# A change to a kernel

A Trainium2 kernel in raw Bass. Each change is traced through the code before it is run; then its result is given, and at the end why.

## The inputs

From the reference program:

~~~python
D_MODEL = 1024
BATCH = 1
SEQ = 256
DEPTH = 2
HEAD_DIM = 64
N_A_LAYERS = DEPTH // 2
N_B_LAYERS = DEPTH - N_A_LAYERS
MEM_LEN = 256
MEM_HEADS = 4
MEM_W = MEM_HEADS * HEAD_DIM
CONV_W = D_MODEL - MEM_W
CONV_K = 31
NSA_HEADS = (D_MODEL - MEM_W) // HEAD_DIM
NSA_W = NSA_HEADS * HEAD_DIM
NSA_KV_GROUPS = 2
HEADS_PER_GROUP = NSA_HEADS // NSA_KV_GROUPS
CMP_L = 32
CMP_STRIDE = 16
CMP_HID = 256
SEL_L = 64
N_SEL = 16
WIN = 512
Q_BLOCK = 128
D_FF = 4 * D_MODEL
KV_W = 6 * NSA_KV_GROUPS * HEAD_DIM
A_IN_W = 2 * CONV_W + MEM_W
B_IN_W = NSA_W + MEM_W + 3 * NSA_HEADS
DEPTH_2 = 1
SB_HEADS = 8
SB_HEAD_DIM = 64
MLA_HEADS = 8
QK_NOPE_DIM = 64
QK_ROPE_DIM = 32
V_HEAD_DIM = 64
Q_LORA_RANK = 256
KV_LORA_RANK = 128
SB_WIDTH = SB_HEADS * SB_HEAD_DIM
MLA_WIDTH = MLA_HEADS * V_HEAD_DIM
D_MIX = SB_WIDTH + MLA_WIDTH
IN_COLS = 3 * SB_WIDTH + Q_LORA_RANK + KV_LORA_RANK + QK_ROPE_DIM
D_FF_2 = 2816
CONV_WIDTH = 3
PLE_DIM = 256
ROPE_THETA = 10000.0
NORM_EPS = 1e-6
def setup_inputs(seed=0):
    out = dict(first_inputs(seed))
    for name, value in second_inputs(seed + 1).items():
        if name != "x":
            out[name + "_2"] = value
    return out
def setup_inputs(seed=0):
    import zlib
    import numpy as np
    out = dict(_drawn_inputs(seed))
    spreads = {}
    factors = {'mem_norm_g': 6.416,
     'mem_q_norm_g': 8.0,
     'mem_k_norm_g': 8.0,
     'a_b_glu': 8.0,
     'a_dw_b': 4.307,
     'a_ln_b': 8.0,
     'b_gate_b': 35.692,
     'b_q_norm_g': 6.946,
     'k_norm_g': 7.826,
     'cmp_pe_k': 8.0,
     'cmp_pe_v': 3.367,
     'g_q_lat_2': 8.0,
     'g_kv_lat_2': 3.636,
     'g_grp_sb_2': 12.443,
     'g_grp_mla_2': 11.003,
     'g_post_mix_2': 2.67,
     'conv_b_2': 8.0,
     'g_post_ffn_2': 2.979,
     'g_ple_gate_2': 7.978,
     'b_ple_gate_2': 64.0,
     'g_post_ple_2': 3.126}
    for name, (base, spread) in spreads.items():
        noise = np.random.default_rng([zlib.crc32(name.encode()), seed]).standard_normal(out[name].shape)
        drawn = base * np.exp(spread * noise) if base else spread * noise
        out[name] = __import__('jax').numpy.asarray(drawn.astype(out[name].dtype))
    for name, factor in factors.items():
        out[name] = (out[name] * factor).astype(out[name].dtype)
    return out
~~~

## The kernel

This version passes the check below. Parts that the changes do not touch are left out, as marked.

~~~python
import math
from contextlib import ExitStack
import numpy as np
import concourse.bass as bass
from concourse import mybir
F32 = mybir.dt.float32
F32R = mybir.dt.float32r
BF16 = mybir.dt.bfloat16
I32 = mybir.dt.int32
ALU = mybir.AluOpType
ACT = mybir.ActivationFunctionType
X_AXIS = mybir.AxisListType.X
SEQ = 256
KD = 8
TT = SEQ // 128
# ... lines 16 to 20 left out
MLP_CHUNKS = (8, 8, 8, 8)
UP_CHUNKS = (8, 8, 6)
# ... lines 23 to 28 stand in the diff
ROUNDER = 1.5 * 2.0 ** 23
SIN_LIMIT = 3.1415925
def pi_parts(value):
    parts = []
    for bits in (8, 8):
        scale = 2.0 ** (bits - math.floor(math.log2(value)))
# ... lines 35 to 39 left out
    def add(name, rows, columns, width=256, first=0, column=0):
# ... lines 41 to 74 left out
WEIGHT_BLOCKS = weight_blocks()
NBLOCKS = len(WEIGHT_BLOCKS)
DIRECT = ("cmp_k", "cmp_v", "gates", "q_up", "kv_up", "ple")
# ... lines 78 to 90 stand in the diff
for _name, _width in CONSTS:
    CONST_AT[_name] = (NCONST, _width)
# ... lines 93 to 96 left out
        self.branch, self.tt, self.heads, self.outs = branch, tt, heads, outs
        self.group, self.first, self.last = group, first, last
        self.keys = SEQ if branch == "mem" else 128 * (tt + 1)
# ... lines 100 to 102 left out
        self.keys = 128 * (tt + 1)
        self.heads = [(g, j, branch) for g, j in members for branch in range(2)]
# ... lines 105 to 107 left out
        self.first, self.last = odd == 0, odd == 1
# ... lines 109 to 111 left out
PT_RING = 6
CMP_TRANSPOSED = 5
def group_units():
    units, bursts = [], []
# ... lines 116 to 126 left out
NSA_UNITS, NSA_BURSTS = group_units()
def attention_units(kind):
    units = []
    def group(branch, tt, runs, base):
        for n, heads in enumerate(runs):
            units.append(Unit(branch, tt, heads, [h - base for h in heads], (kind, branch, tt, base),
                              n == 0, n == len(runs) - 1))
    if kind in ("mem0", "mem1"):
# ... lines 135 to 137 left out
        units = NSA_UNITS
# ... lines 139 to 143 left out
ATTENTIONS = ("mem0", "mem1", "nsa", "mla")
UNITS = {kind: attention_units(kind) for kind in ATTENTIONS}
FIRST_UNIT = {}
_n = 0
for _kind in ATTENTIONS:
    FIRST_UNIT[_kind] = _n
    _n += len(UNITS[_kind])
STAT_COL = {}
# ... lines 152 to 154 left out
        STAT_COL[_kind, _u] = _n
        _n += len(_unit.heads)
NSTAT = _n
# ... lines 158 to 161 left out
def psum_tiles():
    out = []
    def linear(stage, n, first=0):
        out.extend((stage, t) for t in range(first, first + n) if psum_of(stage, t) == (stage, t))
    def normed(name, stage, n):
        linear(stage, 2)
        linear(f"{name}.stat", 1)
# ... lines 169 to 182 stand in the diff
                linear(f"{name}.stat", 1)
                linear(f"{name}.bc", 1)
# ... lines 185 to 197 left out
    linear("mem.bc", 1)
# ... lines 199 to 216 stand in the diff
    linear("ks.stat", 1)
# ... lines 218 to 306 left out
    for kind in ("mem0", "mem1"):
# ... lines 308 to 315 left out
WEIGHT_TILES = []
# ... lines 317 to 321 left out
WEIGHTS_OF = {tile: w for w, (_, _, tile) in enumerate(WEIGHT_TILES)}
# ... lines 323 to 338 left out
def build(nc, x_in, mem_in, p_in, pos_in, consts_in, weights_in, out):
    ctx = ExitStack()
    with ctx:
# ... lines 342 to 344 left out
        def sem(name):
            if name not in semaphores:
                semaphores[name] = ctx.enter_context(nc.semaphore(name.replace(".", "_")))
            return semaphores[name]
        def flatten(t):
            return t[:, :, :].rearrange("p a b -> p (a b)")
# ... lines 351 to 353 left out
        with nc.sbuf_tensor("value_hi", [128, 2, 4, 192], F32R) as value_hi:
            pass
        act32 = sb("act32", [128, KD, SEQ])
        act_parts = sb("act_parts", [128, 2, KD, SEQ], F32R)
        act_hi, act_lo = (act_parts[:, part, :, :] for part in range(2))
        split_hi = sb("split_hi", [128, SPLIT, 1024], F32R)
        split_lo = sb("split_lo", [128, SPLIT, 1024], F32R)
        with nc.sbuf_tensor("mlp_parts", [128, 2, KD, SEQ], F32R) as mlp_parts:
            mlp_hi, mlp_lo = (mlp_parts[:, part, :, :] for part in range(2))
        with nc.sbuf_tensor("query_stack", [128, 12, SEQ], F32R) as query_stack:
# ... lines 364 to 366 left out
        sq = sb("sq", [128, KD, SEQ])
# ... lines 368 to 373 stand in the diff
            pass
        with nc.sbuf_tensor("keep_lo", [128, 4, 384], F32R) as keep_lo:
            pass
        otok = sb("otok", [128, TT, 768])
        with nc.sbuf_tensor("decays", [128, 5, 384], F32) as decays:
# ... lines 379 to 389 left out
        unused_roots = sb("unused_roots", [128, 16])
        negmax = sb("negmax", [128, NSTAT])
        rowmax = sb("rowmax", [128, NSTAT])
        rowsum = sb("rowsum", [128, NSTAT])
        rowinv = sb("rowinv", [128, 16])
        with nc.sbuf_tensor("vbd_hi", [128, 2, 384], F32R) as vbd_hi:
            pass
        tmp = sb("tmp", [128, 2, 512])
        with nc.sbuf_tensor("cmppT_hi", [128, 4, 128], F32R) as cmppT_hi, nc.sbuf_tensor("cmppT_lo", [128, 4, 128], F32R) as cmppT_lo:
            pass
        tmp2 = sb("tmp2", [128, 2, 512])
# ... lines 401 to 403 left out
        cmpbias_b = sb("cmpbias_b", [128, 32], BF16)
        gate_tok = sb("gate_tok", [128, TT, 36])
        with nc.sbuf_tensor("hidden_parts", [128, 2, 2, KD, SEQ], F32R) as hidden_parts:
            hidden_hi, hidden_lo = (hidden_parts[:, part, :, :, :] for part in range(2))
        with nc.sbuf_tensor("pt_hi", [128, 512 * PT_RING], F32R) as pt_hi, \
                nc.sbuf_tensor("vbd_lo", [128, 2, 384], F32R) as vbd_lo, nc.sbuf_tensor("beside_vbd", [128, 256], F32), \
                nc.sbuf_tensor("pt_lo", [128, 512 * PT_RING], F32R) as pt_lo, nc.sbuf_tensor("kd_lo", [128, 1024], F32R) as kd_lo_:
            pass
        with nc.sbuf_tensor("gate_weights_hi", [128, KD * 36], F32R) as gate_weights_hi, \
                nc.sbuf_tensor("gate_weights_lo", [128, KD * 36], F32R) as gate_weights_lo:
            pass
        temps = sb("temps", [128, 4 * KD * SEQ])
        hid = temps[:, :]
# ... lines 417 to 422 stand in the diff
        cmph6 = hid[:, 2304:2304 + 384].rearrange("p (c g j n) -> p c g j n", c=2, g=2, j=6)
# ... lines 424 to 455 left out
        pT = sb("pT", [128, 2, SEQ])
        pos = sb("pos", [128, SEQ], I32)
        banks = [ctx.enter_context(nc.psum_tensor(f"bank{n}", [128, 512], F32)) for n in range(NPS)]
        obanks = [ctx.enter_context(nc.psum_tensor(f"obank{n}", [128, 512], F32)) for n in range(2)]
        def const(name, a=0, n=None):
            at, width = CONST_AT[name]
            return C[:, at + a:at + (width if n is None else a + n)]
# ... lines 463 to 499 left out
        def bank(*tile):
            return banks[TILE[tile] % NPS]
# ... lines 502 to 505 left out
        def wait_tile(eng, *tile):
            eng.wait_ge(sem("psum_ready"), TILE[tile] + 1)
        def emptied(*tile):
            return sem(f"bank_emptied{TILE[tile] % NPS}")
        def wait_emptied(eng, *tile):
            eng.wait_ge(emptied(*tile), TILE[tile] // NPS + 1)
# ... lines 512 to 519 left out
        def flat(ap):
            return ap.rearrange("p a b -> p (a b)")
        def bcast(ap, n):
            return ap.unsqueeze(2).to_broadcast([ap.shape[0], ap.shape[1], n])
        def rows(ap, n):
            return ap.unsqueeze(1).to_broadcast([ap.shape[0], n, ap.shape[1]])
# ... lines 526 to 532 left out
        def wait_inverted(eng, name):
            eng.wait_ge(sem("inverted"), inverted.index(name) + 1)
# ... lines 535 to 538 left out
        def _(sp_):
            def load(b):
# ... lines 541 to 547 stand in the diff
                    sp_.wait_ge(sem("x_in" if b == 1 else "consts_in"), 16)
                load(b)
            for t in range(0, KD, 2):
                sp_.wait_ge(sem("result"), t + 2)
                sp_.dma_start(out[:, SEQ * t:SEQ * t + 2 * SEQ], flat(x[:, t:t + 2, :])).then_inc(sem("stored"), 16)
            sp_.wait_ge(sem("stored"), 16 * (KD // 2))
        @block.tensor
        def _(pe):
            def take(*tile):
                n = TILE[tile]
                if n >= NPS:
                    pe.wait_ge(sem(f"bank_emptied{n % NPS}"), n // NPS)
                return banks[n % NPS]
# ... lines 561 to 563 left out
            def mm(dst, lhsT, rhs, start=True, stop=True):
                return nc.tensor.matmul(dst, lhsT, rhs, start=start, stop=stop)
            def ready(last):
                last.then_inc(sem("psum_ready"), 1)
# ... lines 568 to 589 left out
            def linear(stage, first, count, act, arriving=None, arrivals=KD):
                for t in range(first, first + count):
                    w, kts = split_tile(stage, t)
                    dst = take(stage, t)
                    for k in range(kts):
                        if arriving is not None and t == first and k < arrivals:
                            pe.wait_ge(sem(arriving), k + 1)
                        last = product(dst[:, 0:SEQ], [part[:, k, :] for part in w], [part[:, k, :] for part in act],
                                       k == 0, k == kts - 1)
                    ready(last)
# ... lines 600 to 616 left out
            def keep_busy(dst, n):
                for _ in range(n):
                    mm(dst[:, :], ident_b[:, :], rows(cbias_b[:, :], 4))
# ... lines 620 to 646 left out
            def head_stat(name, first=0):
                nt = HEAD_NORMS[name]
                pe.wait_ge(sem(f"{name}.squares"), 1)
                dst = take(f"{name}.stat", 0)
                for tt in range(TT):
                    for k in range(nt):
                        c = tt * 2 * nt + 2 * k
                        last = mm(dst[:, c:c + 2], sq[:, first + k, 128 * tt:128 * tt + 128], const("headsel"))
                ready(last)
# ... lines 656 to 668 left out
            def transpose(dst, src):
                k = src.shape[0]
                return nc.tensor.transpose(dst, src, const("ident")[0:k, 0:k])
# ... lines 672 to 691 left out
            def probs_transposed(kind, u, n):
                slot = (FIRST_UNIT[kind] + n) % 2
                wait_emptied(pe, kind, "S", n)
                dst = take(kind, "T", n)
                for i in range(len(u.heads) * u.keys // 128):
                    last = transpose(dst[:, 128 * i:128 * i + 128], probs[:, slot, 128 * i:128 * i + 128])
                ready(last)
            def outputs(kind, u, n):
# ... lines 700 to 705 left out
                for i, h in enumerate(u.heads):
                    for k in range(nk):
# ... lines 708 to 712 left out
                        c = 128 * (i * nk + k)
# ... lines 714 to 729 stand in the diff
                    for k in range(count):
# ... lines 731 to 733 left out
            def group_scores(n):
# ... lines 735 to 737 left out
                width = 2 * u.keys
                for i, (g, j) in enumerate(u.members):
                    both = dst[:, width * i:width * i + width].rearrange("p (b k) -> p b k", b=2)
                    for part in (kd_hi, kd_lo):
                        mm(both, query_stack[:, 6 * g + j, tok], part[:, :, g, 0:u.keys], part is kd_hi, False)
                    last = mm(both[:, :, 128 * u.tt:128 * u.tt + 128], ident_b[:, :], rows(cbias_b[:, :], 2), False, True)
# ... lines 744 to 750 stand in the diff
                    dst = take("cmp.S", tt)
# ... lines 752 to 832 left out
            def chunk_of(n):
                return [part[:, n % 2, :, :] for part in (hidden_hi, hidden_lo)]
# ... lines 835 to 853 left out
            def block_ready(name, r=0):
                b = BLOCK_AT[name, r, 0]
                pe.wait_ge(sem(f"weights_in{b % RING}"), 16 * (b // RING + 1))
                _, _, kts, _, width = WEIGHT_BLOCKS[b]
# ... lines 858 to 865 left out
            full_bcast("mem")
            linear("a_in", 8, 6, projected)
# ... lines 868 to 884 stand in the diff
                    dst = take(f"{kind}.oT", tt)
# ... lines 886 to 890 left out
            for tt in range(TT):
                wait_emptied(pe, "mem0.oT", tt)
            for t in range(SPLIT):
                w, _ = split_tile("out0", t)
# ... lines 895 to 912 stand in the diff
                    if t == 0:
                        pe.wait_ge(sem("mixed0.act"), k + 1)
# ... lines 915 to 920 left out
            pe.wait_ge(sem("more_consts_in"), 16)
# ... lines 922 to 1171 left out
        def _(act):
            own = [0]
            def settle(ins):
                own[0] += 1
                ins.then_inc(sem("scalar_step"), 1)
                act.wait_ge(sem("scalar_step"), own[0])
            def do(dst, src, func, bias=0.0, scale=1.0, **more):
                return nc.scalar.activation(dst, src, func, bias=bias, scale=scale, **more)
            def copy(dst, src, scale=1.0):
                return nc.scalar.activation(dst, src, ACT.Copy, scale=scale)
            def root(name, n, dim):
                wait_tile(act, f"{name}.stat", 0)
                c = RC[name]
                do(smalls[:, c:c + n], bank(f"{name}.stat", 0)[:, 0:n], ACT.Sqrt, const("eps6"), 1.0 / dim)\
                    .then_inc(emptied(f"{name}.stat", 0), 1)
            root_loads = [0]
            def load_root():
                do(unused_roots[:, root_loads[0]:root_loads[0] + 1], const("eps6"), ACT.Sqrt)
                root_loads[0] += 1
# ... lines 1191 to 1193 left out
            def empty(tile, dst, src, func=ACT.Copy):
                wait_tile(act, *tile)
                return copy(dst, src).then_inc(emptied(*tile), 1)
            def pump(stage, t):
                split_high(act, WEIGHTS_OF[stage, t] + SPLIT)
# ... lines 1199 to 1210 left out
            def exponentials(kind, units=None):
                for n, u in enumerate(UNITS[kind]):
# ... lines 1213 to 1215 left out
                    act.wait_ge(sem("negmax"), FIRST_UNIT[kind] + n + 1)
                    if n >= 2:
                        wait_tile(act, kind, "T", n - 2)
# ... lines 1219 to 1224 left out
                    last.then_inc(emptied(kind, "S", n), 1)
            act.dma_start(flat(x[:, :, :]), x_in).then_inc(sem("x_in"), 16)
# ... lines 1227 to 1235 stand in the diff
            for t in range(KD):
# ... lines 1237 to 1245 left out
            for c in range(CONV_TILES):
# ... lines 1247 to 1256 left out
                if c == 4:
                    wait_emptied(act, "mem.bc", 0)
                    high(flat(hidden_hi[:, 1, :, :]), flat(y[:, :, :]), "mem.high")
            for i in range(2):
                pump("a_in", 12 + i)
# ... lines 1262 to 1301 stand in the diff
                pump(stage, 1)
# ... lines 1303 to 1328 left out
            act.wait_ge(sem("more_consts_in"), 16)
# ... lines 1330 to 1374 left out
                act.wait_ge(sem("negmax"), FIRST_UNIT["mem1"] + n + 1)
# ... lines 1376 to 1447 left out
                act.wait_ge(sem("negmax"), FIRST_UNIT["nsa"] + n + 1)
# ... lines 1449 to 1647 left out
        @block.gpsimd
# ... lines 1649 to 1667 stand in the diff
            low_parts(WEIGHTS_OF["s_val", 3] + 1)
            pool.wait_ge(sem("krope.rotated"), 1)
            pool.wait_ge(sem("low_gpsimd"), LOW_ENGINE[:done[0]].count("gpsimd"))
            nc.gpsimd.tensor_copy(kcat[64:96, :, :], rows(tmp[64:96, 1, 256:512], 8)).then_inc(sem("kcat"), 1)
# ... lines 1672 to 1674 left out
        def _(dve):
# ... lines 1676 to 1679 left out
            def settle(ins=None):
                if ins is not None:
                    step(ins)
                dve.wait_ge(sem("vector_step"), own[0])
            def tt_(dst, a, b, op):
                return nc.vector.tensor_tensor(dst, a, b, op)
            def ts(dst, a, s, op, s2=None, op2=None):
                if op2 is None:
                    return nc.vector.tensor_scalar(dst, a, s, None, op)
                return nc.vector.tensor_scalar(dst, a, s, s2, op, op2)
            def stt(dst, a, s, b, op0, op1):
                return nc.vector.scalar_tensor_tensor(out=dst, in0=a, scalar=s, in1=b, op0=op0, op1=op1)
            inversions, sums = [0], [0]
            def invert(name, n):
                wait_emptied(dve, f"{name}.stat", 0)
                c = RC[name]
                assert inverted[inversions[0]] == name
                inversions[0] += 1
                nc.vector.reciprocal(rc[:, c:c + n], smalls[:, c:c + n]).then_inc(sem("inverted"), 1)
# ... lines 1699 to 1701 left out
            def pump(stage, t):
                split_low(dve, "vector", WEIGHTS_OF[stage, t] + SPLIT)
# ... lines 1704 to 1738 left out
            def normed_heads(name, srcs, dsts, gs):
                for pair in range(len(srcs) // 2):
                    wait_tile(dve, f"{name}.bc", pair)
                    for k in (2 * pair, 2 * pair + 1):
                        last = stt(dsts[k], srcs[k], gs[k], bank(f"{name}.bc", pair)[:, 256 * (k % 2):256 * (k % 2) + 256],
                                   ALU.mult, ALU.mult)
                    last.then_inc(emptied(f"{name}.bc", pair), 1)
            def heads_of(ap, outs):
# ... lines 1747 to 1773 stand in the diff
                us = group_units(kind, group)
                c0 = STAT_COL[kind, us[0][0]]
                total = sum(len(u.heads) for _, u in us)
                wait_emptied(dve, kind, "S", us[-1][0])
                settle(nc.vector.reciprocal(rowinv[:, 0:total], rowsum[:, c0:c0 + total]))
                return us
            def finish_plain(kind, group):
# ... lines 1781 to 1808 left out
            wait_emptied(dve, "mix0.bc", 0)
            conv_at, conv_ready, sum_step = [0], [0], [0, 0]
# ... lines 1811 to 1817 stand in the diff
                    if j == TAPS:
                        dve.wait_ge(sem("vector_step"), max(sum_step))
                        tt_(conv[:, c, :], conv[:, c, :], sums[1], ALU.add).then_inc(sem("conv.done"), 1)
# ... lines 1821 to 1840 left out
            def low_of_mem(half):
                dve.wait_ge(sem("mem.high"), 1)
                part = slice(4 * half, 4 * half + 4)
                low(flat(hidden_lo[:, 1, part, :]), flat(y[:, part, :]), flat(hidden_hi[:, 1, part, :]), "mem.act")
# ... lines 1845 to 1851 stand in the diff
                if c == 3:
                    invert("mem", 2)
                if c == 4:
                    for k in range(4):
# ... lines 1856 to 1862 stand in the diff
                tt_(half[:, 256:512], bank("a_in", 2 * c + 1)[:, 0:SEQ], rb[:, :], ALU.mult).then_inc(sem("glu.gate"), 1)
                if c == 4:
                    for k in range(4, KD):
# ... lines 1866 to 1872 stand in the diff
                    .then_inc(sem("glu.ready"), 1)
                conv_ready[0] += 1
# ... lines 1875 to 1898 stand in the diff
                    part = slice(128 * tt, 128 * tt + 128)
                    tt_(act_lo[:, 6:8, part], bank(f"{kind}.oT", tt)[:, 0:256].rearrange("p (a t) -> p a t", a=2),
# ... lines 1901 to 1925 stand in the diff
                settle(ts(turns, ang, 1.0 / two_pi, ALU.mult, ROUNDER, ALU.add))
# ... lines 1927 to 1974 left out
            dve.wait_ge(sem("more_consts_in"), 16)
# ... lines 1976 to 2029 left out
                stt(negmax[:, c:c + 2], rowmax[:, c:c + 2], -1.0, rc[:, f:f + 3:2], ALU.mult, ALU.mult).then_inc(sem("negmax"), 1)
# ... lines 2031 to 2095 left out
                    bcast(const("headblock")[0:96, :], 64), ALU.mult).then_inc(sem("vbd"), 1)
# ... lines 2097 to 2317 left out
            def beside_mla(w):
# ... lines 2319 to 2328 left out
                    last.then_inc(emptied("sb.bc", 0), 1)
# ... lines 2330 to 2336 stand in the diff
                settle(nc.vector.reciprocal(rc[:, c:c + 1], smalls[:, c + 2:c + 3]))
                ts(otok[:, tt, 0:512], otok[:, tt, 0:512], rc[:, c:c + 1], ALU.mult).then_inc(sem("mla.o"), 1)
            for tt in range(TT):
                wait_tile(dve, "mla.oT", tt)
# ... lines 2341 to 2471 left out
        return _np.concatenate(parts, axis=1)
# ... lines 2473 to 2499 left out
    for n, (name, r0, kts, c0, width) in enumerate(WEIGHT_BLOCKS):
# ... lines 2501 to 2505 left out
def _pack_consts(i):
    import numpy as _np
    out = _np.zeros((128, NCONST), _np.float32)
    def put(name, a):
        a = _np.asarray(a)
        at, width = CONST_AT[name]
        out[:a.shape[0], at:at + width] = a.reshape(a.shape[0], width)
# ... lines 2513 to 2515 left out
        return _np.concatenate([a, a], axis=0)
    for l in range(2):
        vec(f"g_mix{l}", i["norm_mix_g"][l])
        vec(f"g_mlp{l}", i["norm_mlp_g"][l])
        put(f"g_memq{l}", twice(i["mem_q_norm_g"][l])[:, None])
# ... lines 2521 to 2527 stand in the diff
    vec("g_kv", i["kv_norm_g"])
    put("b_gate", _np.tile(i["b_gate_b"][0][None, :], (128, 1)))
# ... lines 2530 to 2567 left out
def kernel(**inputs):
# ... lines 2569 to 2579 left out
    args = [nc.dram_tensor(n, a.shape, _mybir.dt.from_np(a.dtype), kind="ExternalInput").ap() for n, a in arrays.items()]
    args.append(nc.dram_tensor("out_0", [128, KD * SEQ], _mybir.dt.float32, kind="ExternalOutput").ap())
# ... lines 2582 to 2585 left out
~~~

## The check

Each version is built for the chip and then run in the instruction-level simulator with its race detector on. The run must end, and the outputs must be finite and agree with the reference within bounds. A version can fail by a data race, a semaphore race, a deadlock, NaN or inf, wrong values, a read of memory that it has not written, or a refusal by the build. The simulator fills memory that was never written with NaN and refuses most reads of bytes that still belong to an earlier tile.

## Change 1, to the kernel above

~~~diff
--- before.py
+++ after.py
@@ -23,6 +23,10 @@
 SPLIT = 4
 CONV_TILES = 6
 TAPS = 31
+OWN_CONV = 3
+SHIFTS = 4
+SHIFTED_TAPS = 8
+SHIFTED_COLS = SEQ + SHIFTS * (SHIFTED_TAPS - 1)
 PAD = TAPS - 1
 QK_SCALE = 64 ** -0.5
 MLA_SCALE = 96 ** -0.5
@@ -78,13 +82,13 @@
 BLOCK_AT = {(name, r, c): n for n, (name, r, _, c, _) in enumerate(WEIGHT_BLOCKS)}
 CONSTS = [
     ("g_mix0", 8), ("g_mix1", 8), ("g_mlp0", 8), ("g_mlp1", 8), ("g_memq0", 1), ("g_memq1", 1), ("g_memk0", 1),
-    ("g_memk1", 1), ("g_mem", 8), ("b_glu", 12), ("dw", 186), ("dw_b", 6), ("ln_g", 6), ("ln_b", 6), ("ident", 128),
+    ("g_memk1", 1), ("g_mem", 8), ("b_glu", 12), ("dw", 93), ("dw_b", 6), ("ln_g", 6), ("ln_b", 6), ("ident", 128),
     ("ones", 128), ("headsel", 2), ("eps6", 1), ("eps5", 1), ("g_kv", 8),
     ("b_gate", 36), ("g_bq", 1), ("g_k", 3), ("pe_k", 32), ("pe_v", 32), ("w2_k", 256), ("w2_v", 128),
     ("g_smix", 8), ("g_qlat", 2), ("g_kvlat", 1), ("g_sb", 4), ("g_mla", 4), ("g_postmix", 8), ("g_ffn", 8),
     ("g_postffn", 8), ("g_plegate", 8), ("b_plegate", 8), ("g_postple", 8), ("conv_b", 44), ("conv_w", 132),
     ("halfones", 128), ("swap", 96), ("invf", 1), ("cbias", 128), ("sbias", 384), ("negtri", 128), ("negones", 128),
-    ("cmpbias", 32), ("headblock", 6),
+    ("cmpbias", 32), ("headblock", 6), ("dw_shifted", 96),
 ]
 CONST_AT = {}
 NCONST = 0
@@ -169,14 +173,6 @@
         linear(stage, 1, 2)
         linear(f"{name}.bc", 1)
         linear(stage, n - 3, 3)
-    def attention(kind):
-        n = len(UNITS[kind])
-        out.append((kind, "S", 0))
-        for w in range(n + 2):
-            if w + 1 < n:
-                out.append((kind, "S", w + 1))
-            if 1 <= w <= n:
-                out.append((kind, "T", w - 1))
     def mlp(name, into, back, sizes, per):
         for n in range(len(sizes) + 1):
             if n == 0 and per == 2:
@@ -199,18 +195,27 @@
     linear("a_in", 6, 8)
     linear("mem_kv0", 2)
     linear("qm0.stat", 1)
-    linear("mem_kv0", 2, 2)
+    linear("conv.sum", 1)
     linear("qm0.bc", 1)
     linear("mk0.stat", 1)
-    linear("mem_kv1", 2)
+    linear("conv.sum", 1, 1)
     linear("mk0.bc", 1)
+    linear("conv.sum", 1, 2)
+    out.extend(("mem0", "S", n) for n in range(2))
+    linear("mem_kv0", 2, 2)
+    out.append(("mem0", "T", 0))
+    linear("mem_kv1", 1)
+    out.append(("mem0", "S", 2))
+    out.append(("mem0", "T", 1))
+    linear("mem_kv1", 1, 1)
+    out.append(("mem0", "S", 3))
+    linear("mk1.stat", 1)
+    linear("ln.mean", 1)
+    out.extend(("mem0", "T", n) for n in (2, 3))
     linear("mem_kv1", 2, 2)
-    linear("mk1.stat", 1)
-    attention("mem0")
+    linear("ln.var", 1)
     linear("mem0.oT", 2)
     linear("mk1.bc", 1)
-    linear("ln.mean", 1)
-    linear("ln.var", 1)
     linear("out0", 8)
     mlp("mlp0", "mlp_in0", "mlp_out0", MLP_CHUNKS, 1)
     normed("mix1", "kv", 6)
@@ -368,6 +373,8 @@
         mix = act32
         with nc.sbuf_tensor("keep_hi", [128, 4, 384], F32R) as keep_hi:
             pass
+        with nc.sbuf_tensor("shifted", [128, CONV_TILES - OWN_CONV, 4, SHIFTED_COLS], F32) as shifted:
+            pass
         probs = sb("probs", [128, 3, 512])
         probsT = sb("probsT", [128, 2, 512])
         with nc.sbuf_tensor("value_lo", [128, 2, 4, 192], F32R) as value_lo:
@@ -417,6 +424,7 @@
         glu = hid[:, 0:CONV_TILES * (SEQ + PAD)].rearrange("p (c t) -> p c t", c=CONV_TILES)
         conv = hid[:, 4096:4096 + 1536].rearrange("p (c t) -> p c t", c=CONV_TILES)
         conv2 = q[:, 2:8, :]
+        diagonals = [flatten(act32)[:, 0:1024], flatten(act32)[:, 1024:2048], flatten(q)[:, 1024:2048]]
         tkv = hid[:, 6656:6656 + 544].rearrange("p (a t) -> p a t", a=2)
         windows = hid[:, 1024:2048].rearrange("p (a l n) -> p a l n", a=2, l=16)
         cmph = hid[:, 2048:2176].rearrange("p (a c n) -> p a c n", a=2, c=2)
@@ -541,7 +549,18 @@
                 _, _, kts, _, width = WEIGHT_BLOCKS[b]
                 sp_.dma_start(ring[:, b % RING, 0:kts * width], weights_in[b, :, 0:kts * width])\
                    .then_inc(sem(f"weights_in{b % RING}"), 16)
+            def shifted_copies(n):
+                c = OWN_CONV + n
+                sp_.wait_ge(sem("cleared"), 2)
+                sp_.wait_ge(sem("glu.ready"), c + 1)
+                for s in range(SHIFTS):
+                    width = SHIFTED_COLS if s < SHIFTS - 1 else SHIFTED_COLS - SHIFTS
+                    for j in range(4):
+                        sp_.dma_start(shifted[32 * s:32 * s + 32, n, j, 0:width], glu[32 * j:32 * j + 32, c, s:s + width])\
+                           .then_inc(sem(f"conv.shifted{n}"), 16)
             for b in range(NBLOCKS):
+                if OWN_CONV + 8 <= b < CONV_TILES + 8:
+                    shifted_copies(b - OWN_CONV - 8)
                 if b >= RING:
                     block_done(sp_, b - RING)
                 elif b >= 1:
@@ -714,16 +733,17 @@
                         last = mm(dst[:, at:at + 64], probsT[:, slot, c:c + 128], v, k == 0, k == nk - 1)
                 if u.last:
                     last.then_inc(sem("out_ready"), 1)
-            def attention(kind):
-                units = UNITS[kind]
-                scores(kind, units[0], 0)
-                for w in range(len(units) + 2):
-                    if w + 1 < len(units):
-                        scores(kind, units[w + 1], w + 1)
-                    if 1 <= w <= len(units):
-                        probs_transposed(kind, units[w - 1], w - 1)
-                    if w >= 2:
-                        outputs(kind, units[w - 2], w - 2)
+            def shifted_taps(n):
+                pe.wait_ge(sem("conv.diagonals"), 2 + n + 1)
+                pe.wait_ge(sem(f"conv.shifted{n}"), 16 * 4 * SHIFTS)
+                dst = take("conv.sum", n)
+                blocks = diagonals[n].rearrange("p (j k c) -> p j k c", j=4, k=SHIFTED_TAPS)
+                for k in range(SHIFTED_TAPS):
+                    live = slice(0, 32 * min(SHIFTS, TAPS - SHIFTS * k))
+                    for j in range(4):
+                        last = mm(dst[32 * j:32 * j + 32, 0:SEQ], blocks[live, j, k, :],
+                                  shifted[live, n, j, SHIFTS * k:SHIFTS * k + SEQ], k == 0, k == SHIFTED_TAPS - 1)
+                ready(last)
             def query_heads_stat(name, first, count):
                 dst = take(f"{name}.stat", 0)
                 for tt in range(TT):
@@ -744,7 +764,7 @@
                 ready(last)
             def compressed_scores():
                 pe.wait_ge(sem("kcmp"), 1)
-                pe.wait_ge(sem("cmpbias"), 1)
+                pe.wait_ge(sem("bf16_consts"), 1)
                 for t in range(2, KD):
                     wait_emptied(pe, "b_in", t)
                 for tt in range(TT):
@@ -868,17 +888,46 @@
             pe.wait_ge(sem("mem.act"), 2)
             linear("mem_kv0", 0, 2, chunk_of(1))
             head_stat("qm0")
-            linear_tokens("mem_kv0", 2, 2, chunk_of(1))
+            shifted_taps(0)
             head_bcast("qm0")
             head_stat("mk0", 2)
-            linear("mem_kv1", 0, 2, chunk_of(1))
+            shifted_taps(1)
             head_bcast("mk0")
-            linear_tokens("mem_kv1", 2, 2, chunk_of(1))
-            head_stat("mk1", 4)
+            shifted_taps(2)
+            units = UNITS["mem0"]
             wait_emptied(pe, "qm0.bc", 0)
             wait_emptied(pe, "mk0.bc", 0)
+            for n in range(2):
+                scores("mem0", units[n], n)
+            linear_tokens("mem_kv0", 2, 2, chunk_of(1))
+            probs_transposed("mem0", units[0], 0)
+            linear("mem_kv1", 0, 1, chunk_of(1))
+            scores("mem0", units[2], 2)
+            probs_transposed("mem0", units[1], 1)
             wait_emptied(pe, "mem_kv0", 2)
-            attention("mem0")
+            outputs("mem0", units[0], 0)
+            linear("mem_kv1", 1, 1, chunk_of(1))
+            scores("mem0", units[3], 3)
+            outputs("mem0", units[1], 1)
+            head_stat("mk1", 4)
+            dst = take("ln.mean", 0)
+            for c in range(CONV_TILES):
+                if c < OWN_CONV:
+                    pe.wait_ge(sem("conv.done"), c + 1)
+                else:
+                    pe.wait_ge(sem("conv.shifted_done"), c - OWN_CONV + 1)
+                last = mm(dst[:, 0:SEQ], const("ones"), conv[:, c, :], c == 0, c == CONV_TILES - 1)
+            ready(last)
+            for n in (2, 3):
+                probs_transposed("mem0", units[n], n)
+            linear_tokens("mem_kv1", 2, 2, chunk_of(1))
+            for n in (2, 3):
+                outputs("mem0", units[n], n)
+            dst = take("ln.var", 0)
+            for c in range(CONV_TILES):
+                pe.wait_ge(sem("ln.squares"), c + 1)
+                last = mm(dst[:, 0:SEQ], const("ones"), sq[:, c, :], c == 0, c == CONV_TILES - 1)
+            ready(last)
             def mem_out_transposed(kind):
                 for tt in range(TT):
                     pe.wait_ge(sem(f"{kind}.o"), tt + 1)
@@ -895,18 +944,7 @@
                 dst = take("out0", t)
                 for k in range(CONV_TILES, KD):
                     half_products(dst, w, k, act_parts, k == CONV_TILES, False)
-            dst = take("ln.mean", 0)
-            for c in range(CONV_TILES):
-                pe.wait_ge(sem("conv.done"), c + 1)
-                last = mm(dst[:, 0:SEQ], const("ones"), conv[:, c, :], c == 0, c == CONV_TILES - 1)
-            ready(last)
-            dst = take("ln.var", 0)
-            for c in range(CONV_TILES):
-                pe.wait_ge(sem("ln.squares"), c + 1)
-                last = mm(dst[:, 0:SEQ], const("ones"), sq[:, c, :], c == 0, c == CONV_TILES - 1)
-            ready(last)
             pe.wait_ge(sem("bf16_consts"), 1)
-            keep_busy(take("out0", SPLIT), 8)
             for t in range(SPLIT):
                 w, _ = split_tile("out0", t)
                 for k in range(CONV_TILES):
@@ -1227,9 +1265,9 @@
             act.dma_start(C[:, 0:FIRST_CONSTS], consts_in[:, 0:FIRST_CONSTS]).then_inc(sem("consts_in"), 16)
             act.dma_start(flat(y[:, :, :]), mem_in).then_inc(sem("mem_in"), 16)
             act.dma_start(C[:, FIRST_CONSTS:NCONST], consts_in[:, FIRST_CONSTS:NCONST]).then_inc(sem("more_consts_in"), 16)
-            act.dma_start(flat(pT[:, :, :]), p_in).then_inc(sem("p_in"), 16)
-            act.dma_start(pos[:, :], pos_in).then_inc(sem("positions_in"), 16)
-            act.wait_ge(sem("roots_cleared"), 1)
+            act.dma_start(flat(pT[:, :, :]), p_in).then_inc(sem("late_inputs"), 16)
+            act.dma_start(pos[:, :], pos_in).then_inc(sem("late_inputs"), 16)
+            act.wait_ge(sem("cleared"), 1)
             do(unused_roots[:, 15:16], unused_roots[:, 14:15], ACT.Sqrt)
             act.wait_ge(sem("x_in"), 16)
             act.wait_ge(sem("consts_in"), 16)
@@ -1262,40 +1300,48 @@
             wait_emptied(act, "a_in", 12)
             wait_emptied(act, "a_in", 13)
             do(flat(sq[:, 0:2, :]), flat(y[:, 0:2, :]), ACT.Square).then_inc(sem("qm0.squares"), 1)
-            for l in range(2):
-                for t in range(2):
-                    empty((f"mem_kv{l}", t), y[:, 2 + 2 * l + t, :], bank(f"mem_kv{l}", t)[:, 0:SEQ])
-                    pump(f"mem_kv{l}", t)
+            def memory_key_tile(l, t):
+                empty((f"mem_kv{l}", t), y[:, 2 + 2 * l + t, :], bank(f"mem_kv{l}", t)[:, 0:SEQ])
+                pump(f"mem_kv{l}", t)
+            def memory_key_squares(l):
                 for t in range(2):
                     wait_emptied(act, f"mem_kv{l}", t)
                 do(flat(sq[:, 2 + 2 * l:4 + 2 * l, :]), flat(y[:, 2 + 2 * l:4 + 2 * l, :]), ACT.Square)\
                     .then_inc(sem(f"mk{l}.squares"), 1)
-                if l == 0:
-                    root("qm0", 8, 64)
+            def memory_values(l):
                 empty((f"mem_kv{l}", 2), flat(memv[:, l, :, :]), bank(f"mem_kv{l}", 2)[:, :])
                 for t in range(2):
                     pump(f"mem_kv{l}", 2 + t)
-                root(f"mk{l}", 8, 64)
-            exponentials("mem0")
+            for t in range(2):
+                memory_key_tile(0, t)
+            memory_key_squares(0)
+            root("qm0", 8, 64)
+            root("mk0", 8, 64)
+            exponentials("mem0", (0, 1))
+            memory_values(0)
+            memory_key_tile(1, 0)
+            exponentials("mem0", (2,))
+            memory_key_tile(1, 1)
+            memory_key_squares(1)
+            exponentials("mem0", (3,))
+            root("mk1", 8, 64)
+            for c in range(CONV_TILES):
+                act.wait_ge(sem("ln.centered"), c + 1)
+                do(sq[:, c, :], conv2[:, c, :], ACT.Square).then_inc(sem("ln.squares"), 1)
+            memory_values(1)
             def mem_out(kind):
                 for tt in range(TT):
                     wait_tile(act, f"{kind}.oT", tt)
                     copy(act_hi[:, 6:8, 128 * tt:128 * tt + 128],
                          bank(f"{kind}.oT", tt)[:, 0:256].rearrange("p (a t) -> p a t", a=2)).then_inc(sem(f"{kind}.high"), 1)
-            mem_out("mem0")
-            load_root()
-            for c in range(CONV_TILES):
-                act.wait_ge(sem("ln.centered"), c + 1)
-                do(sq[:, c, :], conv2[:, c, :], ACT.Square).then_inc(sem("ln.squares"), 1)
             wait_tile(act, "ln.var", 0)
             do(tmp[:, 0, 0:256], bank("ln.var", 0)[:, 0:SEQ], ACT.Sqrt, const("eps5"), 1.0 / 768)\
                 .then_inc(emptied("ln.var", 0), 1)
             do(unused_roots[:, 14:15], const("eps5"), ACT.Silu)
+            mem_out("mem0")
             for c in range(CONV_TILES):
                 act.wait_ge(sem("ln.scaled"), c + 1)
-                for dst in (mix, act_hi):
-                    last = do(dst[:, c, :], conv2[:, c, :], ACT.Silu, const("ln_b", c, 1), const("ln_g", c, 1))
-                last.then_inc(sem("mixed0.high"), 1)
+                do(mix[:, c, :], conv2[:, c, :], ACT.Silu, const("ln_b", c, 1), const("ln_g", c, 1)).then_inc(sem("mixed0.value"), 1)
             def norm_of(name, stage):
                 pump(stage, 0)
                 root(name, 2, 1024)
@@ -1649,19 +1695,36 @@
         def _(pool):
             def tt_(dst, a, b, op):
                 return nc.gpsimd.tensor_tensor(dst, a, b, op)
-            nc.gpsimd.memset(unused_roots[:, :], 0.0).then_inc(sem("roots_cleared"), 1)
-            nc.gpsimd.memset(glu[:, :, 0:PAD], 0.0).then_inc(sem("glu.padded"), 1)
+            nc.gpsimd.memset(unused_roots[:, :], 0.0).then_inc(sem("cleared"), 1)
+            nc.gpsimd.memset(glu[:, :, 0:PAD], 0.0).then_inc(sem("cleared"), 1)
             done = [0]
             def low_parts(upto):
                 while done[0] < min(upto, NTILES):
                     split_low(pool, "gpsimd", done[0])
                     done[0] += 1
+            pool.wait_ge(sem("more_consts_in"), 16)
+            folded_ident, stacked_ident = (flatten(tmp)[:, 512 * i:512 * i + 64 // (i + 1)] for i in range(2))
+            tt_(folded_ident, const("ident", 0, 64), const("ident", 64, 64), ALU.add).then_inc(sem("conv.diagonals"), 1)
+            pool.wait_ge(sem("conv.diagonals"), 1)
+            tt_(stacked_ident, folded_ident[:, 0:32], folded_ident[:, 32:64], ALU.add).then_inc(sem("conv.diagonals"), 1)
+            pool.wait_ge(sem("conv.diagonals"), 2)
+            def conv_diagonals(n):
+                tt_(diagonals[n].rearrange("p (b c) -> p b c", c=32), rows(stacked_ident, 32),
+                    bcast(const("dw_shifted", 32 * n, 32), 32), ALU.mult).then_inc(sem("conv.diagonals"), 1)
+            wait_inverted(pool, "mix0")
+            conv_diagonals(0)
+            low_parts(2 * SPLIT)
+            conv_diagonals(1)
             low_parts(3 * SPLIT)
-            pool.wait_ge(sem("more_consts_in"), 16)
+            conv_diagonals(2)
             nc.gpsimd.tensor_copy(ident_b[:, :], const("ident"))
             nc.gpsimd.tensor_copy(cbias_b[:, :], const("cbias"))
-            nc.gpsimd.tensor_copy(cmpbias_b[:, :], const("cmpbias")).then_inc(sem("cmpbias"), 1)
+            nc.gpsimd.tensor_copy(cmpbias_b[:, :], const("cmpbias"))
             nc.gpsimd.tensor_copy(sbias_b[:, :], const("sbias")).then_inc(sem("bf16_consts"), 1)
+            low_parts(WEIGHTS_OF["out0", SPLIT - 1] + 1)
+            for c in range(CONV_TILES):
+                pool.wait_ge(sem("mixed0.value"), c + 1)
+                nc.gpsimd.tensor_copy(act_hi[:, c, :], mix[:, c, :]).then_inc(sem("mixed0.high"), 1)
             low_parts(WEIGHTS_OF["kv", 5] + 1)
             wait_tile(pool, "kv", 0)
             nc.gpsimd.memset(tkv[:, :, 256:272], 0.0).then_inc(sem("tkv.padded"), 1)
@@ -1747,27 +1810,19 @@
                 v = ap.rearrange("p (h d) -> p h d", d=64)
                 s = outs[1] - outs[0] if len(outs) > 1 else 1
                 return v[:, outs[0]:outs[-1] + 1:s, :]
-            def attention(kind, finish, between=None):
-                units = UNITS[kind]
-                scale = MLA_SCALE if kind == "mla" else QK_SCALE
-                for w in range(len(units) + 2):
-                    if w < len(units):
-                        u = units[w]
-                        nh, c = len(u.heads), STAT_COL[kind, w]
-                        wait_tile(dve, kind, "S", w)
-                        s = bank(kind, "S", w)[:, 0:nh * u.keys].rearrange("p (h k) -> p h k", h=nh)
-                        settle(nc.vector.reduce_max(rowmax[:, c:c + nh], s, X_AXIS))
-                        ts(negmax[:, c:c + nh], rowmax[:, c:c + nh], -scale, ALU.mult).then_inc(sem("negmax"), 1)
-                    if 1 <= w <= len(units):
-                        slot = (FIRST_UNIT[kind] + w - 1) % 2
-                        n = len(units[w - 1].heads) * units[w - 1].keys
-                        wait_tile(dve, kind, "T", w - 1)
-                        nc.vector.tensor_copy(probsT[:, slot, 0:n], bank(kind, "T", w - 1)[:, 0:n])\
-                            .then_inc(emptied(kind, "T", w - 1), 1)
-                    if between is not None:
-                        between(w)
-                    if w >= 2 and units[w - 2].last:
-                        finish(kind, units[w - 2].group)
+            def unit_maximum(kind, n):
+                u = UNITS[kind][n]
+                nh, c = len(u.heads), STAT_COL[kind, n]
+                wait_tile(dve, kind, "S", n)
+                s = bank(kind, "S", n)[:, 0:nh * u.keys].rearrange("p (h k) -> p h k", h=nh)
+                settle(nc.vector.reduce_max(rowmax[:, c:c + nh], s, X_AXIS))
+                ts(negmax[:, c:c + nh], rowmax[:, c:c + nh], -(MLA_SCALE if kind == "mla" else QK_SCALE), ALU.mult)\
+                    .then_inc(sem("negmax"), 1)
+            def unit_transposed(kind, n):
+                slot = (FIRST_UNIT[kind] + n) % 2
+                cols = len(UNITS[kind][n].heads) * UNITS[kind][n].keys
+                wait_tile(dve, kind, "T", n)
+                nc.vector.tensor_copy(probsT[:, slot, 0:cols], bank(kind, "T", n)[:, 0:cols]).then_inc(emptied(kind, "T", n), 1)
             def group_units(kind, group):
                 return [(n, u) for n, u in enumerate(UNITS[kind]) if u.group == group]
             def inverse_sums(kind, group):
@@ -1811,7 +1866,7 @@
             def taps(n):
                 for _ in range(n):
                     c, j = divmod(conv_at[0], TAPS + 1)
-                    if c >= conv_ready[0]:
+                    if c >= min(conv_ready[0], OWN_CONV):
                         return
                     conv_at[0] += 1
                     sums = [obanks[0][:, SEQ * i:SEQ * i + SEQ] for i in range(2)]
@@ -1845,7 +1900,7 @@
             def gate_released(c):
                 dve.wait_ge(sem("glu.ready"), c + 1)
                 dve.sem_inc(emptied("a_in", 2 * c + 1), 1)
-            dve.wait_ge(sem("glu.padded"), 1)
+            dve.wait_ge(sem("cleared"), 2)
             for c in range(CONV_TILES):
                 half = tmp2[:, c % 2, :]
                 scaled(("a_in", 2 * c), half[:, 0:256], bank("a_in", 2 * c)[:, 0:SEQ], rb[:, :])
@@ -1856,7 +1911,7 @@
                         normalise_mem(k)
                 if c == 5:
                     low_of_mem(0)
-                taps(5)
+                taps(4 if c < 4 else 2)
                 if c >= 1:
                     gate_released(c - 1)
                 wait_tile(dve, "a_in", 2 * c + 1)
@@ -1866,7 +1921,7 @@
                         normalise_mem(k)
                 if c == 5:
                     low_of_mem(1)
-                taps(5)
+                taps(4 if c < 4 else 2)
                 dve.wait_ge(sem("glu.sigmoid"), c + 1)
                 wait_emptied(dve, "a_in", 2 * c)
                 stt(glu[:, c, PAD:PAD + SEQ], half[:, 0:256], const("b_glu", c, 1), sigmoid_of(c), ALU.add, ALU.mult)\
@@ -1875,24 +1930,56 @@
             dve.wait_ge(sem("mem.act"), 2)
             for t in range(2):
                 scaled(("a_in", 12 + t), y[:, t, :], bank("a_in", 12 + t)[:, 0:SEQ], rb[:, :])
-                taps(6)
+                taps(4)
                 if t == 0:
                     gate_released(CONV_TILES - 1)
-            taps(16)
-            invert("qm0", 8)
-            taps(14)
-            normed_heads("qm0", [y[:, t, :] for t in range(2)], [q[:, t, :] for t in range(2)], [const("g_memq0")] * 2)
-            taps(4)
             def memory_keys(l):
                 normed_heads(f"mk{l}", [y[:, 2 + 2 * l + t, :] for t in range(2)], [memk[:, l, t, :] for t in range(2)],
                              [const(f"g_memk{l}")] * 2)
+            def shifted_sum(n):
+                c = OWN_CONV + n
+                wait_tile(dve, "conv.sum", n)
+                ts(conv[:, c, :], bank("conv.sum", n)[:, 0:SEQ], const("dw_b", c, 1), ALU.add).then_inc(sem("conv.shifted_done"), 1)
+                dve.wait_ge(sem("conv.shifted_done"), n + 1)
+                dve.sem_inc(emptied("conv.sum", n), 1)
+            taps(8)
+            invert("qm0", 8)
+            taps(8)
+            normed_heads("qm0", [y[:, t, :] for t in range(2)], [q[:, t, :] for t in range(2)], [const("g_memq0")] * 2)
+            shifted_sum(0)
             invert("mk0", 8)
-            taps(14)
+            taps(8)
             memory_keys(0)
-            taps(12)
-            attention("mem0", finish_plain, lambda w: taps(6))
+            shifted_sum(1)
+            taps(6)
+            shifted_sum(2)
+            unit_maximum("mem0", 0)
+            taps(1)
+            unit_maximum("mem0", 1)
+            taps(9)
+            unit_transposed("mem0", 0)
+            taps(6)
+            unit_maximum("mem0", 2)
+            unit_transposed("mem0", 1)
+            taps(OWN_CONV * (TAPS + 1))
+            unit_maximum("mem0", 3)
+            finish_plain("mem0", ("mem0", "mem", 0, 0))
+            dve.wait_ge(sem("conv.done"), OWN_CONV)
+            dve.wait_ge(sem("conv.shifted_done"), CONV_TILES - OWN_CONV)
+            wait_tile(dve, "ln.mean", 0)
+            for c in range(CONV_TILES):
+                ins = stt(conv2[:, c, :], bank("ln.mean", 0)[:, 0:SEQ], -1.0 / 768, conv[:, c, :], ALU.mult, ALU.add)
+                ins.then_inc(sem("ln.centered"), 1)
+            dve.wait_ge(sem("ln.centered"), CONV_TILES)
+            dve.sem_inc(emptied("ln.mean", 0), 1)
+            for n in (2, 3):
+                unit_transposed("mem0", n)
             invert("mk1", 8)
-            taps(10)
+            finish_plain("mem0", ("mem0", "mem", 1, 0))
+            wait_emptied(dve, "ln.var", 0)
+            settle(nc.vector.reciprocal(tmp2[:, 0, 0:256], tmp[:, 0, 0:256]))
+            for c in range(CONV_TILES):
+                tt_(conv2[:, c, :], conv2[:, c, :], tmp2[:, 0, 0:256], ALU.mult).then_inc(sem("ln.scaled"), 1)
             def mem_out(kind):
                 for tt in range(TT):
                     dve.wait_ge(sem(f"{kind}.high"), tt + 1)
@@ -1901,25 +1988,13 @@
                         act_hi[:, 6:8, part].bitcast(F32), ALU.subtract).then_inc(emptied(f"{kind}.oT", tt), 1)
             mem_out("mem0")
             memory_keys(1)
-            taps(CONV_TILES * (TAPS + 1))
-            dve.wait_ge(sem("conv.done"), CONV_TILES)
-            wait_tile(dve, "ln.mean", 0)
-            for c in range(CONV_TILES):
-                ins = stt(conv2[:, c, :], bank("ln.mean", 0)[:, 0:SEQ], -1.0 / 768, conv[:, c, :], ALU.mult, ALU.add)
-                ins.then_inc(sem("ln.centered"), 1)
-            dve.wait_ge(sem("ln.centered"), CONV_TILES)
-            dve.sem_inc(emptied("ln.mean", 0), 1)
-            wait_emptied(dve, "ln.var", 0)
-            settle(nc.vector.reciprocal(tmp2[:, 0, 0:256], tmp[:, 0, 0:256]))
-            for c in range(CONV_TILES):
-                tt_(conv2[:, c, :], conv2[:, c, :], tmp2[:, 0, 0:256], ALU.mult).then_inc(sem("ln.scaled"), 1)
             for c in range(CONV_TILES):
                 dve.wait_ge(sem("mixed0.high"), c + 1)
                 low(act_lo[:, c, :], mix[:, c, :], act_hi[:, c, :], "mixed0.act")
             def rope_angles():
                 f, ang, turns, sin_arg, cos_arg = scratch
                 two_pi = 2 * math.pi
-                dve.wait_ge(sem("positions_in"), 16)
+                dve.wait_ge(sem("late_inputs"), 32)
                 settle(nc.vector.tensor_copy(f, pos[:, :]))
                 settle(ts(ang, f, const("invf"), ALU.mult))
                 yield
@@ -2330,7 +2405,15 @@
                 if w == 5:
                     dve.wait_ge(sem("sb.high"), 1)
                     low(flat(act_lo[:, 0:4, :]), flat(mix[:, 0:4, :]), flat(act_hi[:, 0:4, :]), "o.act")
-            attention("mla", finish_plain, beside_mla)
+            units = UNITS["mla"]
+            for w in range(len(units) + 2):
+                if w < len(units):
+                    unit_maximum("mla", w)
+                if 1 <= w <= len(units):
+                    unit_transposed("mla", w - 1)
+                beside_mla(w)
+                if w >= 2 and units[w - 2].last:
+                    finish_plain("mla", units[w - 2].group)
             for tt in range(TT):
                 c = RC["mla"] + tt
                 dve.wait_ge(sem("mla.root"), tt + 1)
@@ -2521,7 +2604,11 @@
         put(f"g_memk{l}", twice(i["mem_k_norm_g"][l])[:, None])
     vec("g_mem", i["mem_norm_g"])
     vec("b_glu", i["a_b_glu"][0])
-    put("dw", i["a_dw"][0].reshape(31, 6, 128).transpose(2, 1, 0).reshape(128, 186))
+    taps = i["a_dw"][0].reshape(TAPS, CONV_TILES, 128).transpose(2, 1, 0)
+    put("dw", taps[:, :OWN_CONV, :].reshape(128, OWN_CONV * TAPS))
+    shifted = _np.zeros((128, CONV_TILES - OWN_CONV, SHIFTS * SHIFTED_TAPS), _np.float32)
+    shifted[:, :, :TAPS] = taps[:, OWN_CONV:, :]
+    put("dw_shifted", shifted.reshape(4, 32, CONV_TILES - OWN_CONV, SHIFTED_TAPS, SHIFTS).transpose(4, 1, 2, 0, 3).reshape(128, 96))
     vec("dw_b", i["a_dw_b"][0])
     vec("ln_g", i["a_ln_g"][0])
     vec("ln_b", i["a_ln_b"][0])
~~~

### Trace

1. Hunks in diff order.
- New constants: SHIFTS 4, SHIFTED_TAPS 8, SHIFTED_COLS 256 + 28 = 284.
- `CONSTS`: "dw" 186 to 93 columns, "dw_shifted" 96 at the end.
- `psum_tiles`: conv.sum 0..2 added; mem0, ln.mean and ln.var reordered.
- `shifted`: SBUF, 3*4*284*4 = 13632 bytes, scoped; `diagonals` on act32 and q.
- SP: 16 DMAs per shifted tile.
- PE: `shifted_taps`, a new interleave, `keep_busy` removed; cmpbias wait moves to bf16_consts.
- Act: "late_inputs", "cleared", split-up memory steps, `mix` only.
- Pool: diagonals, act_hi copies.
- DVE: helper split, fewer taps, `shifted_sum`, LN moved earlier.
- Packing of "dw" and "dw_shifted".

2. Is the convolution arithmetic right? Packing reshapes channels to (j, i) and taps to (k, s), then transposes to (s, i, n, j, k): partition 32s+i, column 32n+8j+k. `stacked_ident` adds four 32-wide identity blocks, so row 32s+i is 1 at column i. `diagonals[n]` viewed as (j k c) puts the weight at c = i. The matmul gives channel 32j+i the sum over s, k of w[4k+s] * glu[t+4k+s]. Tap 31 does not exist: at k = 7, `live` is 32*min(4, 3) = 96 partitions, excluding s = 3. Arithmetic closes.

3. Are all `shifted` bytes written before use? s = 0..2 get 284 columns; the last read is 28..283. s = 3 gets 280; its last k is 6, reading 24..279. Source ends are 284, 285, 286 and 283, inside SEQ+PAD = 286. The DMA waits `sem("cleared"), 2` for padding and `glu.ready` c+1 for data. PE waits 16*4*4 = 256, the sum of all 16 increments, so no partial count is trusted. Closed.

4. Do four column tiles in one bank disturb one another? Outputs are `dst[32*j:32*j+32, 0:SEQ]`, each with its own start at k = 0. The Trainium skill's PSUM page says the clear covers the bank times the written 32-partition quadrants, and groups in different quadrants are independent. All four begin at row 0, so they are column tiles, not row tiles. Closed.

5. Do the aliases of `shifted` collide? Its scope ends at once, so probs (6144 bytes), probsT (4096) and otok's beginning may overlie it. Exponentials write probs only after negmax, which follows S0. PE issues S0 after `shifted_taps(2)`, and the tensor engine page says MATMULs complete in program order. probsT and otok come later. Closed.

6. Do the diagonal aliases collide? `diagonals[2]` is q columns 1024..2047, tiles 4..7, inside conv2. conv2 is written only after ln.mean, which needs conv.shifted_done 3, hence all shifted matmuls. `mix` is act32, written after ln.scaled, later still. q tiles 0 and 1 hold the query and are not touched. The act32 readers are left out. `folded_ident` and `stacked_ident` sit at tmp columns 0..63 and 512..543; `sigmoid_of` is left out, so its disjointness cannot be checked here. The later Sqrt write to tmp is ordered through the sums. Open only in unseen lines.

7. Does Pool obey its own-engine hazards? `stacked_ident` reads after `conv.diagonals` 1, the diagonals after 2. PE waits 2+n+1: 3, 4, 5, all incremented by Pool alone. All operands are SBUF. Closed.

8. Bank walk. With eight 2 KiB banks and two obanks, NPS is at most 6; take 6. Numbering from mem_kv0 0: kv0_0, kv0_1, qm0.stat, sum0, qm0.bc, mk0.stat (0..5); sum1, mk0.bc, sum2, S0, S1, kv0_2 (6..11); T0, kv1_0, S2, T1, kv1_1, S3 (12..17); mk1.stat, ln.mean, T2, T3, kv1_2, ln.var (18..23); oT0, oT1, mk1.bc. PE's takes follow the same order.
- S0 needs sum0 emptied: `shifted_sum(0)` precedes `invert("mk0", 8)`.
- T0 needs sum1, S2 needs sum2: both are before the unit maxima of 0 and 2.
- S3 needs kv0_2: Act runs `memory_values(0)` before unit 2.
- mk1.stat needs T0, ln.mean needs kv1_0: both are drained earlier.
- oT1 needs ln.mean: DVE increments after centering.
No cycle.

9. Engine waits across the new order. Act's unit 3 needs negmax 4, after all 96 taps, which need only conv_ready 3. PE ln.mean waits conv.done 3 and shifted_done 3. DVE's group-0 finish is fed by `outputs` 0 and 1, already issued. Act's squares wait for ln.centered; T2 and T3 need exponentials 2 and 3, issued before the squares. `memory_values(1)` follows the squares, and ln.var needs only those squares. No cycle.

10. obanks[0] holds DVE's running sums while PE issues outputs. The old code also ran taps between and after mem0 units, but lines 700-705, which choose the bank, are left out. The changed code shortens that interval: own taps end before group 1's outputs.

11. Can SP block? `shifted_copies(2)` stands before block 13 and after block 12's `block_done`. If RING were 2, and mem_kv1's second half were block 10, that wait could need PE to pass mem_kv0 2, after shifted_taps(2). RING is left out; the branch `b == 1 else consts_in` below `b >= RING` is meaningful only for RING of at least 3, which makes it block 9 or an earlier one, split after mem_kv0 0 and 1 at the latest. Closed as far as printed.

12. Pool now waits for mix0 before any low part. If PE needed a Pool-made low part before mix0.stat, that would be a cycle. LOW_ENGINE and the first PE steps are left out; no printed line makes the cycle. Later, `low_parts(WEIGHTS_OF["out0", SPLIT - 1] + 1)` precedes the mixed0 copies, so the first out0 tiles are supplied before Pool waits.

13. Semaphore merging. "cleared" is raised by two ordered Pool memsets; Act needs the first, others the total. The GPSIMD page says the cores are not a mutual barrier, but completion takes all cores, and each core serves its queue in order. "late_inputs" is awaited at 32, the full total of two DMAs. No wait on the former "p_in" is in the diff; an unseen one would hang, but pT's reader is left out.

14. New F32R path: Act writes mix, Pool waits `mixed0.value` c+1, copies to act_hi, and DVE's low waits `mixed0.high` c+1. The bytes and rounding residue stay consistent. ln.squares overwrites sq tiles 4 and 5 after mk1.stat was read, because ln.centered needs ln.mean, issued later on PE. Closed.

15. Weighing: no printed line produces a failure. The riskiest new access is `shifted` under the later probs, closed by S0 following `shifted_taps(2)` on PE. Remaining doubts are hangs in unseen lines: Pool's early wait and "p_in". The forecast is a pass.

Verdict before the run: it passes the check (chance of passing: 66 in 100).

### Result

The version passed the check. It also gave the right result on a Trainium2 chip.

## Why change 1 passed

A near version failed with a semaphore race:

~~~text
SemaphoreRace: PE (I-1006) waits for semaphore $110 conv_shifted >= 256, which can be met by SP (I-82) (incremented it to 16), SP (I-83) (incremented it to 32), SP (I-84) (incremented it to 48), SP (I-85) (incremented it to 64), SP (I-86) (incremented it to 80), SP (I-87) (incremented it to 96), SP (I-88) (incremented it to 112), SP (I-89) (incremented it to 128), SP (I-90) (incremented it to 144), SP (I-91) (incremented it to 160), SP (I-92) (incremented it to 176), SP (I-93) (incremented it to 192), SP (I-94) (incremented it to 208), SP (I-95) (incremented it to 224), SP (I-96) (incremented it to 240), SP (I-97) (incremented it to 256) and also by SP (I-85) (incremented it to 64), SP (I-86 [cut]
~~~

From that version to this one (the hunks that bear on the fault; 4 others are left out):

~~~diff
--- before.py
+++ after.py
@@ -558,5 +558,5 @@
                     for j in range(4):
                         sp_.dma_start(shifted[32 * s:32 * s + 32, n, j, 0:width], glu[32 * j:32 * j + 32, c, s:s + width])\
-                           .then_inc(sem("conv.shifted"), 16)
+                           .then_inc(sem(f"conv.shifted{n}"), 16)
             for b in range(NBLOCKS):
                 if OWN_CONV + 8 <= b < CONV_TILES + 8:
@@ -736,5 +736,5 @@
             def shifted_taps(n):
                 pe.wait_ge(sem("conv.diagonals"), 2 + n + 1)
-                pe.wait_ge(sem("conv.shifted"), 16 * 4 * SHIFTS * (n + 1))
+                pe.wait_ge(sem(f"conv.shifted{n}"), 16 * 4 * SHIFTS)
                 dst = take("conv.sum", n)
                 blocks = diagonals[n].rearrange("p (j k c) -> p j k c", j=4, k=SHIFTED_TAPS)
~~~

The easiest place to break was PE's wait before it reads `shifted`. Each tile is filled by 16 DMAs of 16 increments, 256 in all. SP starts a later tile after `glu.ready` and a block wait; no printed line makes it wait for the earlier copies.

In the near version all 48 copies raised one semaphore, and the wait was `16 * 4 * SHIFTS * (n + 1)`. The message shows PE waiting for `conv_shifted >= 256`, met by SP I-82 to I-97, "and also by" a set that starts at I-85. The rest is cut; likely the second set leaves out early copies and takes in copies of the next tile. The count could then reach 256 while part of tile 0 was missing.

Here the increment goes to `sem(f"conv.shifted{n}")` and the wait is `16 * 4 * SHIFTS`. Only 16 DMAs raise that semaphore, and 256 is their whole sum, so no other set can meet it.

The deciding rule is in the message and in the Trainium skill's DMA page: DMAs in flight that share a semaphore can fill each other's count, and completion is not FIFO per issuing engine. That page reports stale reads on trn2, so the near version's fault could harm a chip, though that was not run.

The trace in hindsight. Step 3 decided it: 256 is "the sum of all 16 increments, so no partial count is trusted". Step 9 is false in "after all 96 taps": `OWN_CONV * (TAPS + 1)` is 96 steps, of which 93 are taps and 3 join the two sums. Its "ln.var needs only those squares" is too narrow: PE issues `outputs` of units 2 and 3 first, and those read the `probsT` that DVE fills in `unit_transposed`; DVE does that before it waits for ln.var, so "No cycle" stands.

Steps 6, 10, 11, 12 and 13 rested on left-out lines: `sigmoid_of` and the act32 readers, the output bank, RING, the early PE order, and any wait on `p_in`. Step 8 took six banks by assumption. The pass settles in the simulator that none of these stops or races this version, and the chip run gave the right result.

To carry over. When several batches of DMAs are issued without waiting for the earlier batch or for the wait that counts it, check that the wait equals the sum of every increment that its semaphore can receive, except those ordered after the wait or after the increments it counts, which here a semaphore for each batch ensures; a cumulative threshold on a shared semaphore can be met by a later batch.
